# A change to a kernel

A Trainium2 kernel in Tile. Each change is traced through the code before it is run; then its result is given, and at the end why.

## The inputs

From the reference program:

~~~python
D_MODEL = 2048
BATCH = 1
SEQ = 256
DEPTH = 1
GLA_HEADS = 4
GLA_DK = D_MODEL // 8
GLA_DV = D_MODEL // 4
GLA_KEY_W = GLA_HEADS * GLA_DK
GLA_VAL_W = GLA_HEADS * GLA_DV
GLA_GATE_RANK = 16
GLA_GATE_TAU = 16.0
GLA_CHUNK = 64
CONV_CH = D_MODEL
CONV_WIDTH = 31
FFN_HIDDEN = (8 * D_MODEL + 3 * 256 - 1) // (3 * 256) * 256
RMS_EPS = 1e-6
LN_EPS = 1e-5
IN_SPLITS = (GLA_KEY_W, GLA_KEY_W, GLA_VAL_W, GLA_VAL_W, GLA_GATE_RANK, 2 * CONV_CH, 2 * D_MODEL)
IN_W = sum(IN_SPLITS)
kernel_name = 'hybrid_gla_conformer_conv_gated_merge'
_drawn_inputs = setup_inputs
def setup_inputs(seed: int = 0) -> dict:
    key = jax.random.key(seed)
    ks = jax.random.split(key, 19)
    L = DEPTH
    def nrm(k, shape, scale):
        return jax.random.normal(k, shape, jnp.float32) * scale
    return {
        'x': nrm(ks[0], (BATCH, SEQ, D_MODEL), 1.0),
        'norm_mix': 1.0 + nrm(ks[1], (L, D_MODEL), 0.02),
        'w_in': nrm(ks[2], (L, D_MODEL, IN_W), D_MODEL ** -0.5),
        'w_alpha2': nrm(ks[3], (L, GLA_GATE_RANK, GLA_KEY_W), GLA_GATE_RANK ** -0.5),
        'b_alpha2': nrm(ks[4], (L, GLA_KEY_W), 0.02),
        'gla_norm': 1.0 + nrm(ks[5], (L, GLA_VAL_W), 0.02),
        'w_o_gla': nrm(ks[6], (L, GLA_VAL_W, D_MODEL), GLA_VAL_W ** -0.5),
        'conv_w': nrm(ks[7], (L, CONV_WIDTH, CONV_CH), CONV_WIDTH ** -0.5),
        'conv_b': nrm(ks[8], (L, CONV_CH), 0.02),
        'conv_norm_g': 1.0 + nrm(ks[9], (L, CONV_CH), 0.02),
        'conv_norm_b': nrm(ks[10], (L, CONV_CH), 0.02),
        'w_pw2': nrm(ks[11], (L, CONV_CH, D_MODEL), CONV_CH ** -0.5),
        'b_pw2': nrm(ks[12], (L, D_MODEL), 0.02),
        'w_out': nrm(ks[13], (L, D_MODEL, D_MODEL), D_MODEL ** -0.5),
        'norm_ffn': 1.0 + nrm(ks[14], (L, D_MODEL), 0.02),
        'w_gate': nrm(ks[15], (L, D_MODEL, FFN_HIDDEN), D_MODEL ** -0.5),
        'w_up': nrm(ks[16], (L, D_MODEL, FFN_HIDDEN), D_MODEL ** -0.5),
        'w_down': nrm(ks[17], (L, FFN_HIDDEN, D_MODEL), FFN_HIDDEN ** -0.5),
        'norm_final': 1.0 + nrm(ks[18], (D_MODEL,), 0.02),
    }
def setup_inputs(seed=0):
    import zlib
    import numpy as np
    out = dict(_drawn_inputs(seed))
    spreads = {}
    factors = {'norm_mix': 3.376,
     'b_alpha2': 8.0,
     'gla_norm': 8.0,
     'conv_b': 16.455,
     'conv_norm_g': 56.408,
     'conv_norm_b': 62.876,
     'b_pw2': 42.136,
     'norm_ffn': 11.474,
     'norm_final': 8.073}
    for name, (base, spread) in spreads.items():
        noise = np.random.default_rng([zlib.crc32(name.encode()), seed]).standard_normal(out[name].shape)
        drawn = base * np.exp(spread * noise) if base else spread * noise
        out[name] = __import__('jax').numpy.asarray(drawn.astype(out[name].dtype))
    for name, factor in factors.items():
        out[name] = (out[name] * factor).astype(out[name].dtype)
    return out
~~~

## The kernel

This version passes the check below.

~~~python
from contextlib import ExitStack, nullcontext
from collections import deque
import concourse.bass as bass
from concourse import mybir
from concourse.masks import make_identity
from concourse._compat import with_exitstack
F32 = mybir.dt.float32
F32R = mybir.dt.float32r
AF = mybir.ActivationFunctionType
ALU = mybir.AluOpType
P = 128
T = 256
D = 2048
KT = D // P
HID = 5632
HT = HID // P
CW = 31
H = 4
NB = 512
Q0, K0, V0, R0, A0, U0, G0, GA0, GB0 = 0, 1024, 2048, 4096, 6144, 6160, 8208, 10256, 12304
P_MIX, P_CB, P_LG, P_LB, P_PB, P_GN, P_NF, P_BA = [i * 16 for i in range(8)]
LOOK = 4
RAW = 3
NA = 44
NPERS = 16
NF = 38
NX = 6
SEVEN = (3, 7)
NS = 8
WARM = 10
BUD, BG, BO = 1.22, 0.95, 1.05
@with_exitstack
def trunk(ctx: ExitStack, tc, xT, par, convw, ws, wal2, nfin, out):
    nc = tc.nc
    cpool = ctx.enter_context(tc.tile_pool(name="cpool", bufs=1))
    pers = ctx.enter_context(tc.tile_pool(name="pers", bufs=NPERS))
    wpool = ctx.enter_context(tc.tile_pool(name="wpool", bufs=LOOK + 1))
    dpool = ctx.enter_context(tc.tile_pool(name="dpool", bufs=1, space=bass.MemoryType.DRAM))
    mx = ExitStack()
    apool = mx.enter_context(tc.tile_pool(name="apool", bufs=NA, reuse_waits="tile"))
    tpool = mx.enter_context(tc.tile_pool(name="tpool", bufs=8, reuse_waits="tile"))
    ffn = {}
    pacc = ctx.enter_context(tc.tile_pool(name="pacc", bufs=8, space=bass.MemoryType.PSUM))
    uid = [0]
    def nm(s):
        uid[0] += 1
        return f"{s}_{uid[0]}"
    def atile(shape, dt=F32, s="a"):
        if ffn:
            return ffn["f"].tile(shape, dt, tag="f", name=nm(s))
        return apool.tile(shape, dt, tag="a", name=nm(s))
    def ttile(s="t"):
        if ffn:
            return atile([P, T], F32, s)
        return tpool.tile([P, T], F32, tag="t", name=nm(s))
    def ptile(dt=F32, s="p"):
        return pers.tile([P, NB], dt, tag="p", name=nm(s))
    def misc(shape=(P, 512)):
        return pacc.tile(list(shape), F32, tag="acc", name=nm("m"))
    v, sc, pe = nc.vector, nc.scalar, nc.tensor
    pr = cpool.tile([P, 8 * 16], F32, tag="pr", name="pr")
    nc.scalar.dma_start(pr, par)
    ones = cpool.tile([P, P], F32, tag="ones", name="ones")
    v.memset(ones, 1.0 / D)
    onesh = cpool.tile([P, P], F32, tag="onesh", name="onesh")
    v.memset(onesh, 1.0 / 512)
    eps6 = cpool.tile([P, 1], F32, tag="eps6", name="eps6")
    v.memset(eps6, 1e-6)
    eps5 = cpool.tile([P, 1], F32, tag="eps5", name="eps5")
    v.memset(eps5, 1e-5)
    ident = cpool.tile([P, P], F32, tag="ident", name="ident")
    make_identity(nc, ident)
    warm = misc()
    for i in range(WARM):
        pe.matmul(warm[:, 0:P], lhsT=ones, rhs=ones, start=True, stop=True)
    cw = cpool.tile([P, KT, CW], F32, tag="cw", name="cw")
    wa = []
    alr = cpool.tile([16, T], F32, tag="alr", name="alr")
    rstd = cpool.tile([P, T], F32, tag="rstd", name="rstd")
    dummy = cpool.tile([P, 1], F32, tag="dummy", name="dummy")
    ss = cpool.tile([P, 2, 5], F32, tag="ss", name="ss")
    def pcol(off, i):
        return pr[:, off + i:off + i + 1]
    def split(dst, src):
        sc.copy(dst[:, 0:T], src)
        v.tensor_tensor(dst[:, T:2 * T], src, dst[:, 0:T].bitcast(F32), op=ALU.subtract)
    tick = [0]
    order = {}
    done = set()
    class Work:
        def __init__(self):
            self.steps, self.last = deque(), 0
        def add(self, cost, fn, delay=0):
            self.steps.append((cost, fn, delay))
        def mark(self, name):
            self.add(0.0, lambda: done.add(name))
        def ready(self):
            return self.steps and self.last + self.steps[0][2] <= tick[0]
        def step(self):
            cost, fn, _ = self.steps.popleft()
            with ExitStack() as es:
                for e in "vp":
                    if e in order:
                        es.enter_context(tc.issue_after(order[e]))
                fn()
            self.last = tick[0]
            return cost
        def drain(self, name):
            while name not in done:
                self.step()
    conv_w_, gla_w_ = Work(), Work()
    credit = [0.0]
    def pump(amount):
        tick[0] += 1
        credit[0] = min(credit[0] + amount, 3.0)
        while credit[0] > 0 and (gla_w_.ready() or conv_w_.ready()):
            q = gla_w_ if gla_w_.ready() else conv_w_
            credit[0] -= q.step()
    blocks = []
    def add_block(width, nk, form, xs, evac, before=None, budget=BUD):
        blocks.append(dict(width=width, nk=nk, form=form, xs=xs, evac=evac,
                           before=before, budget=budget))
    loads = []
    staged = {}
    nload = [0]
    raws = {}
    def load_next():
        i = nload[0]
        if i >= len(loads):
            half_ahead()
            return
        nload[0] += 1
        g, e, n, k, kp, width = loads[i]
        first = i < len(blocks[0]["chunks"])
        if 0 < i and first:
            x_load(k, kp)
        if first or e == 0:
            size = n if first else 2 * n
            raw = (atile([P, NB], s="raw") if kp == 1 else
                   wpool.tile([P, 4 * NB], F32, tag="raw", name=nm("raw"), bufs=RAW))
            with tc.issue_after(order["s"]) if "s" in order else nullcontext():
                d = nc.sync.dma_start(raw[:, 0:size], ws[g, :, e:e + size])
            raws["t"] = raw
            if i == 0:
                order["s"] = d.ins
        r0 = 0 if first else e
        r = raws["t"][:, r0:r0 + n]
        if i == 0:
            x_load(k, kp)
        hi, lo = (wpool.tile([P, kp, width], F32R, tag=t, name=nm(t)) for t in ("hi", "lo"))
        fl = lambda t: t.rearrange("p k n -> p (k n)")
        order["a"] = sc.copy(fl(hi), r).ins
        gs = [x_gain(j) for j in range(k, k + kp)] if first else []
        order["v"] = v.tensor_tensor(fl(lo), r, fl(hi).bitcast(F32), op=ALU.subtract).ins
        for x in gs:
            XU.append(atile([P, 2 * T], F32R, "xu"))
            with tc.issue_after(order["a"]), tc.issue_after(order["v"]):
                split(XU[-1], x)
        staged[i] = (hi, lo)
    def run_blocks():
        group = 0
        for b in blocks:
            b["first"] = len(loads)
            kp = 2 * NB // b["width"]
            b["chunks"] = [(k, kp) for k in range(0, b["nk"], kp)]
            if b is blocks[0]:
                b["chunks"] = [(k, 1) for k in range(NS)] + b["chunks"][NS // 2:]
            for k, kp in b["chunks"]:
                at = k * b["width"]
                loads.append((group + at // (4 * NB), at % (4 * NB), kp * b["width"], k, kp, b["width"]))
            group += b["nk"] * b["width"] // (4 * NB)
        for b in blocks:
            if b["before"]:
                b["before"]()
            nch = len(b["chunks"])
            nt = b["width"] // P if b["form"] != "A" else 2
            acc = {}
            def part(c, n):
                hi, lo = staged[b["first"] + c]
                if c == 0:
                    acc[n] = pacc.tile([P, NB], F32, tag="acc", name=nm("acc"))
                a = acc[n]
                k0, kp = b["chunks"][c]
                for kk in range(kp):
                    k = k0 + kk
                    st, en = k == 0, k == b["nk"] - 1
                    x = b["xs"]()[k]
                    if b["form"] == "A":
                        xh, xl = x[n] if isinstance(x, list) else (
                            x[:, i * T + n * P:i * T + (n + 1) * P] for i in range(2))
                        pe.matmul(a, lhsT=xh, rhs=hi[:, kk, :], start=st, stop=False)
                        pe.matmul(a, lhsT=xh, rhs=lo[:, kk, :], start=False, stop=False)
                        last = pe.matmul(a, lhsT=xl, rhs=hi[:, kk, :], start=False, stop=en)
                    else:
                        xh, xl = x[:, 0:T], x[:, T:2 * T]
                        wh = hi[:, kk, n * P:(n + 1) * P]
                        wl = lo[:, kk, n * P:(n + 1) * P]
                        if b["form"] == "M":
                            pe.matmul(a, lhsT=wh, rhs=x, start=st, stop=False)
                            last = pe.matmul(a[:, T:2 * T], lhsT=wl, rhs=xh, start=False, stop=en)
                        else:
                            a1 = a[:, 0:T]
                            pe.matmul(a1, lhsT=wh, rhs=xh, start=st, stop=False)
                            pe.matmul(a1, lhsT=wh, rhs=xl, start=False, stop=False)
                            last = pe.matmul(a1, lhsT=wl, rhs=xh, start=False, stop=en)
                order["p"] = last.ins
                if c == nch - 1:
                    b["evac"](n, acc.pop(n))
            for c in range(nch):
                while nload[0] + halves[0] <= b["first"] + c + LOOK:
                    load_next()
                for n in range(nt):
                    part(c, n)
                del staged[b["first"] + c]
                pump(b["budget"])
    def merged_sum(a, bias=None):
        t1 = ttile("ms")
        if bias is None:
            sc.copy(t1, a[:, 0:T])
        else:
            sc.activation(t1, a[:, 0:T], AF.Identity, bias=bias)
        t2 = ttile("mt")
        v.tensor_tensor(t2, a[:, T:2 * T], t1, op=ALU.add)
        return t2
    def rms_bcast(dst, acc_t, mat, eps):
        m = misc()
        pe.matmul(m[:, 0:T], lhsT=mat, rhs=acc_t, start=True, stop=True)
        s = ttile("rs")
        sc.activation(s, m[:, 0:T], AF.Sqrt, bias=eps)
        v.reciprocal(dst, s)
    xp = []
    XU = []
    X = []
    ssum = []
    def x_load(k0, kp):
        if k0 % 2 == 0:
            xp.append(atile([P, 2, T], s="x"))
        with tc.issue_after(order["s"]):
            d = nc.sync.dma_start(xp[-1][:, k0 % 2:k0 % 2 + kp, :], xT[:, k0:k0 + kp, :])
        order["s"] = d.ins
    def x_gain(k):
        g = ttile("xg")
        v.tensor_scalar(g, xp[k // 2][:, k % 2, :], pcol(P_MIX, k), None, op0=ALU.mult)
        return g
    def x_sq(i):
        def f():
            q = atile([P, 2, T], s="sq")
            sc.activation(q, xp[i], AF.Square)
            if ssum:
                o = atile([P, 2, T], s="ssum")
                v.tensor_tensor(o, ssum[-1], q, op=ALU.add)
                ssum.append(o)
            else:
                ssum.append(q)
        return f
    def x_fold():
        f = ttile("sf")
        v.tensor_tensor(f, ssum[-1][:, 0, :], ssum[-1][:, 1, :], op=ALU.add)
        ssum.append(f)
    def x_norm():
        for i in range(8):
            conv_w_.add(0.6, x_sq(i))
        conv_w_.add(0.4, x_fold)
        conv_w_.add(1.7, lambda: rms_bcast(rstd, ssum[-1], ones, eps6), 1)
        conv_w_.mark("rstd")
        with tc.issue_after(order["s"]):
            nc.sync.dma_start(cw, convw)
        for i in range(2):
            wa.append(atile([16, NB], s="wa"))
            nc.sync.dma_start(wa[i], wal2[:, i * NB:(i + 1) * NB])
        for k in range(KT):
            conv_w_.add(0.7, x_scaled(k))
        conv_w_.mark("x")
    def x_scaled(k):
        def f():
            s = ptile(F32R, "xs")
            t = ttile("xn")
            v.scalar_tensor_tensor(t, in0=xp[k // 2][:, k % 2, :], scalar=pcol(P_MIX, k), in1=rstd,
                                   op0=ALU.mult, op1=ALU.mult)
            split(s, t)
            X.append(s)
        return f
    U = {}
    YC = {}
    US = {}
    def u_tile(i):
        if i // 2 not in U:
            U[i // 2] = atile([P, 2, T], s="u")
        return U[i // 2][:, i % 2, :]
    NU = 2
    def val_evac(blk):
        def f(n, a):
            u = u_tile(4 * blk + n)
            sc.copy(u, a[:, 0:T])
            v.tensor_tensor(u, a[:, T:2 * T], u, op=ALU.add)
        return f
    def gate_evac(blk):
        def f(n, a):
            i = 4 * blk + n
            if blk == 0 and n == 0:
                conv_w_.drain("rstd")
            t = merged_sum(a)
            s = ttile("sg")
            if blk < NU:
                v.tensor_tensor(s, t, rstd, op=ALU.mult)
                sc.activation(s, s, AF.Sigmoid)
                v.tensor_tensor(s, s, rstd, op=ALU.mult)
            else:
                sc.activation(s, t, AF.Sigmoid)
            v.tensor_tensor(u_tile(i), u_tile(i), s, op=ALU.mult)
            if n % 2:
                conv(i // 2)
        return f
    def conv(p):
        def first(j):
            def f():
                if j == 0:
                    YC[p] = atile([P, 2, T], s="yc")
                i = 2 * p + j
                sc.activation(YC[p][:, j, :], u_tile(i), AF.Identity,
                              scale=cw[:, i, CW - 1:CW], bias=pcol(P_CB, i))
            return f
        def tap(d, j):
            def f():
                i = 2 * p + j
                y = YC[p][:, j, :]
                v.scalar_tensor_tensor(y[:, d:T], in0=u_tile(i)[:, 0:T - d],
                                       scalar=cw[:, i, CW - 1 - d:CW - d], in1=y[:, d:T],
                                       op0=ALU.mult, op1=ALU.add)
            return f
        conv_w_.add(0.0, first(0))
        conv_w_.add(0.0, first(1))
        for d in range(1, CW):
            for j in range(2):
                conv_w_.add(0.37, tap(d, j))
    def layernorm():
        tmp = {}
        mu = cpool.tile([P, T], F32, tag="mu", name="mu")
        rs = cpool.tile([P, T], F32, tag="lnrs", name="lnrs")
        def addup(src, i):
            def f():
                if i == 0:
                    return
                o = atile([P, 2, T], s="ls")
                v.tensor_tensor(o, tmp["s"] if i > 1 else src(0), src(i), op=ALU.add)
                tmp["s"] = o
            return f
        def fold():
            o = ttile("lf")
            v.tensor_tensor(o, tmp["s"][:, 0, :], tmp["s"][:, 1, :], op=ALU.add)
            tmp["f"] = o
        for i in range(8):
            conv_w_.add(0.6, addup(lambda j: YC[j], i))
        conv_w_.add(0.35, fold)
        def mean():
            m = misc()
            pe.matmul(m[:, 0:T], lhsT=ones, rhs=tmp["f"], start=True, stop=True)
            sc.copy(mu, m[:, 0:T])
        conv_w_.add(0, mean, 2)
        def center(i):
            def f():
                v.tensor_tensor(YC[i], YC[i], mu.unsqueeze(1).broadcast_to([P, 2, T]), op=ALU.subtract)
                q = atile([P, 2, T], s="lq")
                sc.activation(q, YC[i], AF.Square)
                tmp[i] = q
            return f
        for i in range(8):
            conv_w_.add(0.6, center(i))
            conv_w_.add(0.6, addup(lambda j: tmp[j], i))
        conv_w_.add(0.35, fold)
        conv_w_.add(1.7, lambda: rms_bcast(rs, tmp["f"], ones, eps5), 2)
        def scale(i):
            def f():
                v.tensor_tensor(YC[i], YC[i], rs.unsqueeze(1).broadcast_to([P, 2, T]), op=ALU.mult)
                for j in range(2):
                    t = 2 * i + j
                    s = ttile("us")
                    sc.activation(s, YC[i][:, j, :], AF.Silu, scale=pcol(P_LG, t), bias=pcol(P_LB, t))
                    US[t] = atile([P, 2 * T], F32R, "us")
                    split(US[t], s)
            return f
        for i in range(8):
            conv_w_.add(1.3, scale(i))
        conv_w_.mark("conv")
    QK = {}
    VT = {}
    SR = {}
    OG = {}
    def qk_evac(which, blk):
        def f_(n, a):
            h, j = (4 * blk + n) // 2, n % 2
            if j == 0:
                QK[which, h] = atile([P, 2, T], s=which)
            d = QK[which, h][:, j, :]
            f = 1.0 / 16 if which == "q" else 1.0
            sc.activation(d, a[:, 0:T], AF.Copy, scale=f)
            v.scalar_tensor_tensor(d, in0=a[:, T:2 * T], scalar=f, in1=d, op0=ALU.mult, op1=ALU.add)
        return f_
    def v_evac(h):
        def f(n, a):
            VT[h, n] = atile([P, NB], s="v")
            sc.copy(VT[h, n], a)
        return f
    def alr_evac(n, a):
        sc.copy(alr, a[0:16, 0:T])
    def pair_evac(store, fn, s, after=None):
        def mk(blk):
            def f(n, a):
                i = 4 * blk + n
                if i % 2 == 0:
                    store[i // 2] = atile([P, 2, T], s=s)
                sc.activation(store[i // 2][:, i % 2, :], merged_sum(a), fn)
                if after and n == 3:
                    after(blk)
            return f
        return mk
    ST = [dict() for _ in range(H)]
    def c4(t):
        return t.rearrange("p j (c s) -> p (j c) s", s=64)
    def gla_att(h):
        st = ST[h]
        def z():
            m = misc()
            st["m"] = m
            for j in range(2):
                i = 2 * h + j
                pe.matmul(m[:, j * T:(j + 1) * T], lhsT=wa[i // 4][:, i % 4 * P:(i % 4 + 1) * P],
                          rhs=alr, start=True, stop=True)
        def decay():
            mn = atile([P, 2, T], s="mn")
            ab = atile([P, 2, T], s="ab")
            m = st.pop("m")
            for j in range(2):
                i = 2 * h + j
                mj = m[:, j * T:(j + 1) * T]
                sc.activation(ab[:, j, :], mj, AF.Abs, bias=pcol(P_BA, i))
                v.tensor_scalar(mn[:, j, :], mj, pcol(P_BA, i), 0.0, op0=ALU.add, op1=ALU.min)
            sc.activation(ab, ab, AF.Exp, scale=-1.0)
            sc.activation(ab, ab, AF.Ln, bias=1.0)
            st.update(b=mn, ab=ab)
        def decay2():
            v.tensor_tensor(st["b"], st["b"], st.pop("ab"), op=ALU.subtract)
        def cum(d):
            def f():
                o = atile([P, 2, T], s="cs")
                a_, o_ = c4(st["b"]), c4(o)
                sc.copy(o_[:, :, 0:d], a_[:, :, 0:d])
                v.tensor_tensor(o_[:, :, d:64], a_[:, :, d:64], a_[:, :, 0:64 - d], op=ALU.add)
                st["b"] = o
            return f
        def keys():
            b = st.pop("b")
            eb = atile([P, 2, T], s="eb")
            sc.activation(eb, b, AF.Exp, scale=1.0 / 16)
            en = atile([P, 2, 2, 64], s="en")
            odd = b.rearrange("p j (c h s) -> p j c h s", h=2, s=64)[:, :, :, 1, :]
            for j in range(2):
                sc.activation(en[:, j], odd[:, j], AF.Exp, scale=-1.0 / 16)
            df = atile([P, 2, T], s="df")
            v.tensor_tensor(c4(df), c4(b)[:, :, 63:64].broadcast_to([P, 8, 64]), c4(b), op=ALU.subtract)
            st.update(eb=eb, en=en, df=df)
        def keys2():
            df = st.pop("df")
            dk = atile([P, 2, T], s="dk")
            sc.activation(dk, df, AF.Exp, scale=1.0 / 16)
            dq = atile([P, 2, 2, 64], s="dq")
            even = df.rearrange("p j (c h s) -> p j c h s", h=2, s=64)[:, :, :, 0, :]
            for j in range(2):
                sc.activation(dq[:, j], even[:, j], AF.Exp, scale=-1.0 / 16)
            st.update(dk=dk, dq=dq, qs=[], ks=[])
        def queries(j):
            def f():
                eb, q = (t[:, j, :].rearrange("p (c s) -> p c s", s=64) for t in (st["eb"], QK["q", h]))
                dq = st["dq"][:, j]
                a = atile([P, 6, 64], s="qs")
                v.tensor_tensor(a[:, 0:4:2, :], q[:, 0::2, :], dq, op=ALU.mult)
                v.tensor_tensor(a[:, 1:4:2, :], q[:, 1::2, :], eb[:, 1::2, :], op=ALU.mult)
                v.tensor_tensor(a[:, 4, :], q[:, 2, :], eb[:, 2, :], op=ALU.mult)
                v.tensor_scalar(a[:, 5, :], a[:, 3, :], eb[:, 2, 63:64], None, op0=ALU.mult)
                st["qs"].append(a)
            return f
        def prods(j):
            def f():
                eb, dk, k = (t[:, j, :].rearrange("p (c s) -> p c s", s=64)
                             for t in (st["eb"], st["dk"], QK["k", h]))
                en = st["en"][:, j]
                a = atile([P, 6, 64], s="ks")
                v.tensor_tensor(a[:, 0::4, :], k[:, 0::2, :], dk[:, 0::2, :], op=ALU.mult)
                v.tensor_tensor(a[:, 1::4, :], k[:, 1::2, :], en, op=ALU.mult)
                v.tensor_tensor(a[:, 3, :], k[:, 1, :], dk[:, 1, :], op=ALU.mult)
                v.tensor_scalar(a[:, 2, :], a[:, 0, :], eb[:, 1, 63:64], None, op0=ALU.mult)
                st["ks"].append(a)
            return f
        def att():
            m = misc()
            qs, ks = st.pop("qs"), st.pop("ks")
            for c, ko, qo in ((0, 0, 0), (1, 4, 2), (2, 2, 4)):
                for j in range(2):
                    pe.matmul(m[:, c * P:(c + 1) * P], lhsT=ks[j][:, ko:ko + 2, :],
                              rhs=qs[j][:, qo:qo + 2, :], start=j == 0, stop=j == 1)
            raw = atile([P, 3 * P], s="at")
            sc.copy(raw, m[:, 0:3 * P])
            two = raw[:, 0:2 * P].rearrange("p (a b) -> p a b", a=2)
            nc.gpsimd.affine_select(out=two, in_=two, pattern=[[0, 2], [1, P]], compare_op=ALU.is_ge,
                                    fill=0.0, base=0, channel_multiplier=-1)
            st["at"] = raw
            for x in ("eb", "en", "dk", "dq"):
                st.pop(x)
        gla_w_.add(0.0, z, 1)
        gla_w_.add(0.7, decay, 1)
        gla_w_.add(0.6, decay2, 1)
        for d in (1, 2, 4, 8, 16, 32):
            gla_w_.add(0.6, cum(d), 1)
        gla_w_.add(0.6, keys, 1)
        gla_w_.add(0.0, keys2, 1)
        gla_w_.add(0.7, queries(0), 1)
        gla_w_.add(0.7, queries(1), 1)
        gla_w_.add(0.7, prods(0), 1)
        gla_w_.add(0.7, prods(1), 1)
        gla_w_.add(0.0, att, 2)
    def gla_out(h):
        st = ST[h]
        def outp(pp):
            def f():
                at = st["at"]
                m = misc()
                for q in range(2):
                    e = 2 * pp + q
                    es = slice(e * P, (e + 1) * P)
                    o = m[:, q * T:(q + 1) * T]
                    pe.matmul(o[:, 0:P], lhsT=VT[h, 0][:, es], rhs=at[:, 0:P], start=True, stop=True)
                    pe.matmul(o[:, P:T], lhsT=VT[h, 0][:, es], rhs=at[:, 2 * P:3 * P], start=True, stop=False)
                    pe.matmul(o[:, P:T], lhsT=VT[h, 1][:, es], rhs=at[:, P:2 * P], start=False, stop=True)
                t = atile([P, 2, T], s="o")
                sc.copy(t.rearrange("p a b -> p (a b)"), m)
                q_ = atile([P, 2, T], s="oq")
                sc.activation(q_, t, AF.Square)
                st["o", pp], st["q", pp] = t, q_
            return f
        def add():
            s2 = atile([P, 2, T], s="os")
            v.tensor_tensor(s2, st.pop(("q", 0)), st.pop(("q", 1)), op=ALU.add)
            s1 = ttile("of")
            v.tensor_tensor(s1, s2[:, 0, :], s2[:, 1, :], op=ALU.add)
            st["s1"] = s1
        def norm():
            r = atile([P, T], s="orr")
            rms_bcast(r, st.pop("s1"), onesh, eps6)
            st["r"] = r
        gla_w_.add(0.0, outp(0), 2)
        gla_w_.add(0.0, outp(1), 1)
        gla_w_.add(1.0, add, 1)
        gla_w_.add(1.7, norm, 1)
    def gla_gate(h):
        st = ST[h]
        def gate(e):
            def f():
                i = 4 * h + e
                t = ttile("og")
                v.scalar_tensor_tensor(t, in0=st["o", e // 2][:, e % 2, :], scalar=pcol(P_GN, i),
                                       in1=SR[i // 2][:, i % 2, :], op0=ALU.mult, op1=ALU.mult)
                t2 = ttile("og2")
                v.tensor_tensor(t2, t, st["r"], op=ALU.mult)
                OG[i] = atile([P, 2 * T], F32R, "ogs")
                split(OG[i], t2)
            return f
        for e in range(4):
            gla_w_.add(1.0, gate(e), 1)
        gla_w_.mark(("gla", h))
    SGA, SGB = {}, {}
    MG = {}
    XR = {}
    H2 = {}
    Y2 = []
    HS = {}
    GT = {}
    HTK = {}
    sums = {}
    def o_evac(blk):
        def f(n, a):
            i = 4 * blk + n
            t = merged_sum(a)
            g = SGA[i // 2][:, i % 2, :]
            v.tensor_tensor(g, t, g, op=ALU.mult)
        return f
    def pw_evac(blk):
        def f(n, a):
            i = 4 * blk + n
            t = merged_sum(a, pcol(P_PB, i))
            u = ttile("mg")
            v.tensor_tensor(u, t, SGB[i // 2][:, i % 2, :], op=ALU.mult)
            w = ttile("mg2")
            v.tensor_tensor(w, u, SGA[i // 2][:, i % 2, :], op=ALU.add)
            MG[i] = ptile(F32R, "mgs")
            split(MG[i], w)
        return f
    def out_before(blk):
        def f():
            if blk == 0:
                mx.close()
                es = ctx.enter_context
                ffn["f"] = es(tc.tile_pool(name="fpool", bufs=NF, reuse_waits="tile"))
                ffn["x"] = es(tc.tile_pool(name="xpool", bufs=NX, reuse_waits="tile"))
            for i in range(2 * blk, 2 * blk + 2):
                XR[i] = atile([P, 2, T], s="xr")
                nc.sync.dma_start(XR[i], xT[:, 2 * i:2 * i + 2, :])
        return f
    def out_evac(blk):
        def f(n, a):
            i = 4 * blk + n
            t = merged_sum(a)
            if i % 2 == 0:
                H2[i // 2] = atile([P, 2, T], s="h2")
            h = H2[i // 2][:, i % 2, :]
            v.tensor_tensor(h, t, XR[i // 2][:, i % 2, :], op=ALU.add)
            if i % 2 == 0:
                YP[i // 2] = atile([P, 2, T], s="yp")
            y = YP[i // 2][:, i % 2, :]
            v.tensor_scalar(y, h, pcol(P_NF, i), None, op0=ALU.mult)
            s = atile([P, 2 * T], F32R, "y2s")
            split(s, y)
            Y2.append(s)
            if i % 2 == 1:
                token_sums(i // 2, YP.pop(i // 2))
                q = atile([P, 2, T], s="hq")
                sc.activation(q, H2[i // 2], AF.Square)
                if i > 1:
                    o = atile([P, 2, T], s="hss")
                    v.tensor_tensor(o, sums["h"], q, op=ALU.add)
                    q = o
                sums["h"] = q
            if i == 15:
                fo = ttile("hf")
                v.tensor_tensor(fo, sums["h"][:, 0, :], sums["h"][:, 1, :], op=ALU.add)
                sums["f"] = fo
        return f
    r2 = cpool.tile([P, 2], F32, tag="r2", name="r2")
    H0, H1 = slice(0, P), slice(P, T)
    YP, SY, DY = {}, {}, {}
    HSV, HSD = {}, {}
    kp = tc.keep_in_program_order
    def token_sums(p, y):
        if p in SEVEN:
            f = atile([P, 4, P], s="sf")
            v.tensor_tensor(f[:, 0], y[:, 0, H1], y[:, 1, H1], op=ALU.subtract)
            v.tensor_tensor(f[:, 1], f[:, 0], y[:, 0, H0], op=ALU.subtract)
            v.tensor_tensor(f[:, 2], y[:, 0, H0], y[:, 0, H1], op=ALU.subtract)
            v.tensor_tensor(f[:, 3], y[:, 1, H0], f[:, 1], op=ALU.add)
            SY[p] = [atile([P, 4, P], F32R, "sy") for _ in range(2)]
            hi, lo = SY[p]
        else:
            f = atile([P, 2, P], s="df")
            v.tensor_tensor(f, y[:, :, H0], y[:, :, H1], op=ALU.subtract)
            DY[p] = atile([P, 2, 2, P], F32R, "dy")
            hi, lo = DY[p][:, 0], DY[p][:, 1]
        sc.copy(hi, f)
        v.tensor_tensor(lo, f, hi.bitcast(F32), op=ALU.subtract)
    gu = [("gu", b, p, "S" if p in SEVEN else "P") for b in range(11) for p in range(8)]
    HORDER = [9, 10] + list(range(9))
    dn = [("dn", q, p, "D") for q in range(2) for p in range(22)]
    steps = gu + dn
    halves = [0]
    prepared = {}
    g0 = [0]
    vt = dict(d=0.0, p=0.0)
    def wsrc(i):
        what, b, p, _ = steps[i]
        if what == "gu":
            return [(g0[0] + 8 * b + 4 * n + p // 2, p % 2 * 2 * NB) for n in range(2)]
        k2 = 2 * HORDER[p // 2] + p % 2
        return [(g0[0] + 88 + 11 * (2 * b + n) + k2 // 2, k2 % 2 * 2 * NB) for n in range(2)]
    def wt(tag):
        return wpool.tile([P, 2, NB], F32R, tag=tag, name=nm(tag))
    def xt(s, dt=F32R):
        return ffn["x"].tile([P, 2, NB], dt, tag="x", name=nm(s))
    def cast(dst, src):
        kp(sc.copy(dst, src))
    def sub(dst, src, hi):
        kp(v.tensor_tensor(dst, src, hi.bitcast(F32), op=ALU.subtract))
    def step_ops(i):
        kind = steps[i][3]
        w = prepared[i] = {}
        def load():
            raw = w["raw"] = wpool.tile([P, 2, 2, NB], F32, tag="raw", name=nm("raw"), bufs=RAW)
            for n, (g, at) in enumerate(wsrc(i)):
                kp(nc.sync.dma_start(raw[:, n], ws[g, :, at:at + 2 * NB].rearrange("p (k n) -> p k n", k=2)))
        def hi_of(key, src, tile):
            def f():
                w[key] = [tile("hi"), None]
                cast(w[key][0], src())
            return f
        def lo_of(key, src, tile):
            def f():
                hi = w[key][0]
                w[key][1] = tile("lo")
                sub(w[key][1], src(), hi)
            return f
        r = lambda n: lambda: w["raw"][:, n]
        if kind != "S":
            return [(0, "s", 0, load)] + [op for h in range(2) for op in
                                          ((h, "a", 0, hi_of(h, r(h), wt)), (h, "d", 1.224, lo_of(h, r(h), wt)))]
        def t13():
            raw = w["raw"]
            t = w["t"] = xt("t13", F32)
            fl = raw.rearrange("p a k n -> p (a k) n")
            kp(v.tensor_tensor(t, fl[:, 0::3], raw[:, 1, 0:1].broadcast_to([P, 2, NB]), op=ALU.add))
        def t2():
            raw = w["raw"]
            kp(v.tensor_tensor(raw[:, 1, 0], w["t"][:, 1], raw[:, 0, 0], op=ALU.add))
        def t4():
            raw = w["raw"]
            kp(v.tensor_tensor(w["t"][:, 0], raw[:, 1, 0], raw[:, 0, 1], op=ALU.add))
        def hi4():
            t = w["t4"] = xt("t4")
            cast(t[:, 0], w["t"][:, 0])
        def lo4():
            sub(w["t4"][:, 1], w["t"][:, 0], w["t4"][:, 0])
            del w["t"]
        tt = lambda: w["t"]
        return [(0, "s", 0, load), (0, "a", 0, hi_of(0, r(0), wt)), (0, "d", 1.224, t13),
                (0, "a", 0, hi_of("t13", tt, xt)), (0, "d", 1.224, lo_of(0, r(0), wt)), (0, "d", 0.684, t2),
                (1, "a", 0, hi_of(1, r(1), wt)), (1, "d", 1.224, lo_of("t13", tt, xt)), (1, "d", 0.684, t4),
                (1, "a", 0, hi4), (1, "d", 1.224, lo_of(1, r(1), wt)), (1, "d", 0.684, lo4)]
    todo = deque()
    listed = [0]
    def fill():
        if len(todo) < 8 and listed[0] < len(steps):
            i = listed[0]
            listed[0] += 1
            todo.extend((2 * i + h, e, c, f) for h, e, c, f in step_ops(i))
    def next_prep(upto):
        fill()
        if not todo or todo[0][0] > upto:
            return False
        vector = False
        while todo and todo[0][0] <= upto and not (vector and todo[0][1] == "d"):
            _, e, cost, f = todo.popleft()
            f()
            vt["d"] += cost
            vector = vector or e == "d"
            fill()
        return True
    def half_ahead():
        while next_prep(halves[0]):
            pass
        halves[0] += 1
    def y_op(k, t):
        return [Y2[k][:, i * T + t * P:i * T + (t + 1) * P] for i in range(2)]
    def products(i):
        what, b, p, kind = steps[i]
        w = prepared[i]
        half = lambda key, j: [t[:, j] for t in w[key]]
        if what == "dn":
            hb = HORDER[p // 2]
            out = []
            for t in range(2):
                for n in range(2):
                    prs = []
                    for j in range(2):
                        jj = slice((p % 2 * 2 + j) * P, (p % 2 * 2 + j + 1) * P)
                        prs.append(([x[:, jj] for x in HSV[hb, t]], half(n, j)))
                    out.append(((t, n), prs))
            return out
        k0, k1 = 2 * p, 2 * p + 1
        if kind == "P":
            dd = [[DY[p][:, i, j] for i in range(2)] for j in range(2)]
            return [(2, [(y_op(k0 + j, 0), half(0, j)) for j in range(2)]),
                    (4, [(y_op(k0 + j, 1), half(0, j)) for j in range(2)]),
                    (5, [(y_op(k0 + j, 1), half(1, j)) for j in range(2)]),
                    (3, [(dd[j], half(1, j)) for j in range(2)])]
        s = [[t[:, j] for t in SY[p]] for j in range(4)]
        t4 = [w["t4"][:, 0], w["t4"][:, 1]]
        return [(1, [(y_op(k0, 0), half(0, 0))]),
                (6, [(s[1], half(1, 0))]),
                (7, [(s[2], half("t13", 1))]),
                (2, [(y_op(k1, 0), half(0, 1))]),
                (4, [(y_op(k1, 1), t4)]),
                (5, [(s[0], half("t13", 0))]),
                (3, [(s[3], half(1, 1))])]
    evac = deque()
    turns = deque()
    def pump_d():
        while vt["d"] < vt["p"]:
            if evac and evac[0][0] <= vt["d"]:
                _, cost, f = evac.popleft()
                vt["d"] += cost
                f()
            elif next_prep(2 * cur[0] + 4):
                pass
            elif evac and evac[0][0] <= vt["p"]:
                vt["d"] = max(vt["d"], evac[0][0])
            else:
                vt["d"] = vt["p"]
    cur = [0]
    def turn(ready, f):
        turns.append((ready, 0.45, f))
    def later(cost, f, wait=0.0):
        evac.append((vt["p"] + wait, cost, f))
    def gu_evac(blk):
        e = {}
        def new(key):
            e[key] = atile([P, NB], s=key)
            return e[key]
        tt = lambda dst, x, y, op=ALU.add: kp(v.tensor_tensor(dst, x, y, op=op))
        def silu(t, n):
            kp(sc.activation(t, t, AF.Silu, scale=r2[:, n:n + 1]))
        def b1(a):
            kp(sc.copy(new("s"), a))
        def b6(a):
            tt(new("u2"), a, e["s"])
        def b7(a):
            tt(new("u3"), a, e["u2"])
        def b2(a):
            tt(e["s"], a, e["s"])
            silu(e["s"], 0)
        def b4(a):
            tt(new("g"), a, e["u3"])
            silu(e["g"], 1)
        def b5(a):
            tt(e["u3"], a, e["u3"], ALU.subtract)
            tt(e["u2"], a, e["u2"], ALU.subtract)
        def gated(key, g, n):
            x = e[key]
            kp(v.scalar_tensor_tensor(x, in0=x, scalar=r2[:, n:n + 1], in1=e[g], op0=ALU.mult, op1=ALU.mult))
            back(blk, n, x)
        def b3(a):
            tt(e["u2"], a, e["u2"])
        def done_bank(b, a):
            if b == 1:
                b1(a)
            elif b == 5:
                later(1.4, lambda: b5(a))
            elif b == 3:
                later(0.7, lambda: b3(a))
                later(0.7, lambda: gated("u3", "g", 1))
                later(0.7, lambda: gated("u2", "s", 0))
            else:
                later(0.7, lambda: {6: b6, 7: b7, 2: b2, 4: b4}[b](a))
        return done_bank
    def back(blk, n, x):
        st = {}
        def t():
            m = misc()
            for j in range(4):
                kp(pe.transpose(m[:, j * P:(j + 1) * P], x[:, j * P:(j + 1) * P], ident))
            later(0.7, lambda: cut(m), 0.2)
        def cut(m):
            hi, lo = HSV[blk, n] = ptile(F32R, "hsh"), ptile(F32R, "hsl")
            cast(hi, m)
            sub(lo, m, hi)
            if blk not in HORDER[:2]:
                d = HSD[blk, n] = dpool.tile([2, P, NB], F32, tag=f"hs{blk}{n}", name=nm("hsd"))
                for z, q in enumerate((hi, lo)):
                    nc.gpsimd.dma_start(d[z], q.bitcast(F32))
        turn(vt["p"] + 4.0, t)
    def reload(blk):
        for n in range(2):
            if blk == 8:
                h = xt("hr")
                hi, lo = h[:, 0], h[:, 1]
            else:
                hi, lo = (atile([P, NB], F32R, "hr") for _ in range(2))
            for z, q in enumerate((hi, lo)):
                kp(nc.sync.dma_start(q.bitcast(F32), HSD[blk, n][z]))
            HSV[blk, n] = (hi, lo)
    def h2_norm():
        m = misc()
        for h in range(2):
            kp(pe.matmul(m[:, h:h + 1], lhsT=sums["f"][:, h * P:(h + 1) * P], rhs=ones[:, 0:1],
                         start=True, stop=True))
        s = cpool.tile([P, 2], F32, tag="r2s", name="r2s")
        kp(sc.activation(s, m[:, 0:2], AF.Sqrt, bias=eps6))
        later(0.2, lambda: kp(v.reciprocal(r2, s)), 0.5)
    def h2_turn(th, nb):
        def f():
            m = misc()
            for q in range(4):
                i = 4 * nb + q
                kp(pe.transpose(m[:, q * P:(q + 1) * P], H2[i // 2][:, i % 2, th * P:(th + 1) * P], ident))
            HTK[th, nb] = ptile(s="htk")
            kp(sc.copy(HTK[th, nb], m))
        return f
    NFT = {}
    def dn_evac(q):
        def add(t, nb, a, p0=0, p1=NB, c=None):
            h = HTK[t, nb]
            kp(v.tensor_tensor(h[:, p0:p1], a[:, p0:p1], h[:, p0:p1], op=ALU.add))
            sq = atile([P, NB], s="dq")
            c = nb if c is None else c
            kp(sc.activation(sq[:, p0:p1], h[:, p0:p1], AF.Square, accum_out=ss[:, t, c:c + 1]))
        def scaled(t, nb):
            h = HTK[t, nb]
            kp(v.tensor_tensor(h, h, NFT[nb], op=ALU.mult))
        def final(t, a):
            add(t, 3, a, 0, 256, 3)
            add(t, 3, a, 256, 512, 4)
            s1 = cpool.tile([P, 1], F32, tag=f"s1{t}", name=nm("s1"))
            kp(v.reduce_sum(s1, ss[:, t, :], axis=mybir.AxisListType.X))
            s2 = cpool.tile([P, 1], F32, tag=f"s2{t}", name=nm("s2"))
            kp(sc.activation(s2, s1, AF.Sqrt, scale=1.0 / D, bias=eps6))
            s3 = cpool.tile([P, 1], F32, tag=f"s3{t}", name=nm("s3"))
            kp(v.reciprocal(s3, s2))
            for m in (0, 1, 3, 2):
                o = atile([P, NB], s="fin")
                if m % 3:
                    kp(sc.mul(o, HTK[t, m], s3))
                elif m == 3:
                    kp(v.scalar_tensor_tensor(o, in0=HTK[t, 3], scalar=s3, in1=NFT[3], op0=ALU.mult,
                                              op1=ALU.mult))
                else:
                    kp(v.tensor_scalar(o, HTK[t, m], s3, None, op0=ALU.mult))
                kp(nc.sync.dma_start(out[t * P:(t + 1) * P, m * NB:(m + 1) * NB], o))
        def done_bank(b, a):
            t, n = b
            nb = 2 * q + n
            if nb == 3:
                later(1.5, lambda: final(t, a))
            else:
                later(0.7, lambda: add(t, nb, a))
                later(0.7, lambda: scaled(t, nb))
        return done_bank
    def run_ffn():
        for r, (f, c) in enumerate([(h2_norm, 0.25)] + [(h2_turn(th, nb), 0.45) for th in range(2) for nb in range(4)]):
            turns.append((14.0 + 2.5 * r, c, f))
        uses = {}
        for i, (what, b, p, kind) in enumerate(steps):
            for bank in ({"S": (1, 6, 7, 2, 4, 5, 3), "P": (2, 4, 5, 3)}.get(kind) or
                         [(t, n) for t in range(2) for n in range(2)]):
                uses.setdefault((what, b, bank), []).append(i)
        acc, evacs = {}, {}
        i = 0
        while i < len(steps):
            now = [i, i + 1] if i == len(steps) - 2 else [i]
            cur[0] = i
            while next_prep(2 * now[-1] + 1):
                pass
            what, b, p, kind = steps[i]
            if what == "dn" and b == 0:
                if p == 0:
                    for z in range(2):
                        nf = xt("nf", F32)
                        for y in range(2):
                            NFT[2 * z + y] = nf[:, y]
                            kp(nc.sync.dma_start(nf[:, y], nfin[(2 * z + y) * NB:(2 * z + y + 1) * NB]
                                                 .partition_broadcast(P)))
                    Y2.clear(), SY.clear(), DY.clear()
                if p < 9:
                    reload(HORDER[2 + p])
            if what == "dn" and (b, p) == (1, 4):
                kp(sc.activation(dummy, eps6, AF.Sqrt))
            if (what, b) not in evacs:
                evacs[what, b] = (gu_evac if what == "gu" else dn_evac)(b)
            groups = [products(j) for j in now]
            for z in range(len(groups[0])):
                while turns and turns[0][0] <= vt["p"]:
                    _, cost, f = turns.popleft()
                    vt["p"] += cost
                    f()
                for j, g in zip(now, groups):
                    bank, prs = g[z]
                    u = uses[what, b, bank]
                    if j == u[0]:
                        acc[bank] = misc()
                    a = acc[bank]
                    for q, ((xh, xl), (wh, wl)) in enumerate(prs):
                        st, en = j == u[0] and q == 0, j == u[-1] and q == len(prs) - 1
                        kp(pe.matmul(a, lhsT=xh, rhs=wh, start=st, stop=False))
                        kp(pe.matmul(a, lhsT=xh, rhs=wl, start=False, stop=False))
                        kp(pe.matmul(a, lhsT=xl, rhs=wh, start=False, stop=en))
                        vt["p"] += 0.682
                    if j == u[-1]:
                        evacs[what, b](bank, acc.pop(bank))
                pump_d()
            for j in now:
                del prepared[j]
            i += len(now)
        while evac:
            evac.popleft()[2]()
    xu = lambda: XU
    xx = lambda: X
    def b_scaled():
        conv_w_.drain("x")
        xp.clear()
        XU.clear()
        ssum.clear()
    for blk in range(4):
        src = xu if blk < NU else xx
        add_block(NB, KT, "M", src, val_evac(blk),
                  before=b_scaled if blk == NU else None, budget=0.0 if blk == 0 else BG)
        add_block(NB, KT, "M", src, gate_evac(blk),
                  before=x_norm if blk == 0 else None, budget=BG)
    add_block(P, KT, "S", xx, alr_evac)
    for blk in range(2):
        add_block(NB, KT, "M", xx, qk_evac("k", blk))
    for blk in range(2):
        add_block(NB, KT, "M", xx, qk_evac("q", blk))
    def att_all():
        for h in range(H):
            gla_att(h)
    for h in range(4):
        add_block(NB, KT, "A", xx, v_evac(h), before=att_all if h == 0 else None)
    rk = pair_evac(SR, AF.Silu, "sr", after=lambda h: (gla_out(h), gla_gate(h)))
    for blk in range(4):
        add_block(NB, KT, "M", xx, rk(blk))
    ga = pair_evac(SGA, AF.Sigmoid, "sga")
    for blk in range(4):
        add_block(NB, KT, "M", xx, ga(blk), before=layernorm if blk == 0 else None)
    gb = pair_evac(SGB, AF.Sigmoid, "sgb")
    for blk in range(4):
        add_block(NB, KT, "M", xx, gb(blk))
    for blk in range(4):
        add_block(NB, KT, "M", lambda: OG, o_evac(blk),
                  before=(lambda: gla_w_.drain(("gla", 3))) if blk == 0 else None, budget=BO)
    for blk in range(4):
        add_block(NB, KT, "M", lambda: US, pw_evac(blk),
                  before=(lambda: conv_w_.drain("conv")) if blk == 0 else None)
    for blk in range(4):
        add_block(NB, KT, "M", lambda: MG, out_evac(blk), before=out_before(blk))
    g0[0] = sum(b["nk"] * b["width"] for b in blocks) // (4 * NB)
    run_blocks()
    run_ffn()
def kernel(**inputs):
    import numpy as _np
    import concourse.bacc as _bacc
    import concourse.tile as _tile
    from concourse import mybir as _mybir
    from concourse.bass_utils import run_bass_kernel_spmd as _run
    a = {k: _np.asarray(w) for k, w in inputs.items()}
    cols = lambda w: w.reshape(-1, P).T
    par = _np.concatenate([cols(a[n][0]) for n in (
        "norm_mix", "conv_b", "conv_norm_g", "conv_norm_b", "b_pw2", "gla_norm", "norm_ffn", "b_alpha2")]
        + [cols(a["b_alpha2"][0])], axis=1)
    def pack(name, cols, width=NB):
        w = a[name][0]
        for c in cols:
            k = 4 * NB // width
            b = w[:, c:c + width].reshape(-1, k, P, width).transpose(0, 2, 1, 3)
            packed.append(b.reshape(-1, P, 4 * NB))
    def span(c, n):
        return range(c, c + n, NB)
    packed = []
    for c in range(0, D, NB):
        pack("w_in", (U0 + c, G0 + c))
    pack("w_in", (A0,), P)
    for c, n in ((K0, 1024), (Q0, 1024), (V0, D), (R0, D), (GA0, D), (GB0, D)):
        pack("w_in", span(c, n))
    for name in ("w_o_gla", "w_pw2", "w_out"):
        pack(name, span(0, D))
    for c in range(0, HID, NB):
        pack("w_gate", (c,))
        pack("w_up", (c,))
    pack("w_down", span(0, D))
    feeds = {
        "xT": a["x"][0].T.reshape(KT, P, T).transpose(1, 0, 2),
        "par": par,
        "convw": a["conv_w"][0].T.reshape(KT, P, CW).transpose(1, 0, 2),
        "weights": _np.concatenate(packed),
        "w_alpha2": a["w_alpha2"][0],
        "norm_final": a["norm_final"],
    }
    nc = _bacc.Bacc("TRN2", target_bir_lowering=False, num_devices=1)
    arrays, args = {}, []
    for name, w in feeds.items():
        w = _np.ascontiguousarray(w)
        arrays[f"in_{name}_dram"] = w
        args.append(nc.dram_tensor(f"in_{name}_dram", w.shape, _mybir.dt.from_np(w.dtype),
                                   kind="ExternalInput").ap())
    args.append(nc.dram_tensor("out_0_dram", (T, D), _mybir.dt.float32, kind="ExternalOutput").ap())
    with _tile.TileContext(nc) as tc:
        trunk(tc, *args)
    r = _run(nc, [arrays], core_ids=[0])
    return r.results[0]["out_0_dram"].reshape(1, T, D)
~~~

## The check

Each version is built for the chip and then run in the instruction-level simulator with its race detector on. The run must end, and the outputs must be finite and agree with the reference within bounds. A version can fail by a data race, a semaphore race, a deadlock, NaN or inf, wrong values, a read of memory that it has not written, or a refusal by the build. The simulator fills memory that was never written with NaN and refuses most reads of bytes that still belong to an earlier tile. Tile gives a tile its slot at its first write; tiles of one tag take their slots in the order in which the code first writes them, while other ready work may be reordered; a deadlock over slots is found when the kernel is built.

## Change 1, to the kernel above

~~~diff
--- before.py
+++ after.py
@@ -25,7 +25,7 @@
 NPERS = 16
 NF = 38
 NX = 6
-SEVEN = (3, 7)
+SEVEN = [(7,)] + [(2, 7), (2, 4, 7)] * 5
 NS = 8
 WARM = 10
 BUD, BG, BO = 1.22, 0.95, 1.05
@@ -609,8 +609,9 @@
         def f(n, a):
             i = 4 * blk + n
             t = merged_sum(a)
-            if i % 2 == 0:
-                H2[i // 2] = atile([P, 2, T], s="h2")
+            if i % 4 == 0:
+                h2 = ffn["x"].tile([P, 4, T], F32, tag="x", name=nm("h2"))
+                H2[i // 2], H2[i // 2 + 1] = h2[:, 0:2], h2[:, 2:4]
             h = H2[i // 2][:, i % 2, :]
             v.tensor_tensor(h, t, XR[i // 2][:, i % 2, :], op=ALU.add)
             if i % 2 == 0:
@@ -640,22 +641,25 @@
     HSV, HSD = {}, {}
     kp = tc.keep_in_program_order
     def token_sums(p, y):
-        if p in SEVEN:
+        kinds = {k for w, _, q, k in gu if q == p}
+        parts = []
+        if "S" in kinds:
             f = atile([P, 4, P], s="sf")
             v.tensor_tensor(f[:, 0], y[:, 0, H1], y[:, 1, H1], op=ALU.subtract)
             v.tensor_tensor(f[:, 1], f[:, 0], y[:, 0, H0], op=ALU.subtract)
             v.tensor_tensor(f[:, 2], y[:, 0, H0], y[:, 0, H1], op=ALU.subtract)
             v.tensor_tensor(f[:, 3], y[:, 1, H0], f[:, 1], op=ALU.add)
             SY[p] = [atile([P, 4, P], F32R, "sy") for _ in range(2)]
-            hi, lo = SY[p]
-        else:
+            parts.append((f, *SY[p]))
+        if "P" in kinds:
             f = atile([P, 2, P], s="df")
             v.tensor_tensor(f, y[:, :, H0], y[:, :, H1], op=ALU.subtract)
             DY[p] = atile([P, 2, 2, P], F32R, "dy")
-            hi, lo = DY[p][:, 0], DY[p][:, 1]
-        sc.copy(hi, f)
-        v.tensor_tensor(lo, f, hi.bitcast(F32), op=ALU.subtract)
-    gu = [("gu", b, p, "S" if p in SEVEN else "P") for b in range(11) for p in range(8)]
+            parts.append((f, DY[p][:, 0], DY[p][:, 1]))
+        for f, hi, lo in parts:
+            sc.copy(hi, f)
+            v.tensor_tensor(lo, f, hi.bitcast(F32), op=ALU.subtract)
+    gu = [("gu", b, p, "S" if p in SEVEN[b] else "P") for b in range(11) for p in range(8)]
     HORDER = [9, 10] + list(range(9))
     dn = [("dn", q, p, "D") for q in range(2) for p in range(22)]
     steps = gu + dn
@@ -785,13 +789,14 @@
                 _, cost, f = evac.popleft()
                 vt["d"] += cost
                 f()
-            elif next_prep(2 * cur[0] + 4):
+            elif next_prep(2 * cur[0] + 4 + freed[0]):
                 pass
             elif evac and evac[0][0] <= vt["p"]:
                 vt["d"] = max(vt["d"], evac[0][0])
             else:
                 vt["d"] = vt["p"]
     cur = [0]
+    freed = [0]
     def turn(ready, f):
         turns.append((ready, 0.45, f))
     def later(cost, f, wait=0.0):
@@ -827,7 +832,7 @@
             tt(e["u2"], a, e["u2"])
         def done_bank(b, a):
             if b == 1:
-                b1(a)
+                later(0.0, lambda: b1(a))
             elif b == 5:
                 later(1.4, lambda: b5(a))
             elif b == 3:
@@ -921,7 +926,7 @@
         return done_bank
     def run_ffn():
         for r, (f, c) in enumerate([(h2_norm, 0.25)] + [(h2_turn(th, nb), 0.45) for th in range(2) for nb in range(4)]):
-            turns.append((14.0 + 2.5 * r, c, f))
+            turns.append((11.0 + 1.8 * r, c, f))
         uses = {}
         for i, (what, b, p, kind) in enumerate(steps):
             for bank in ({"S": (1, 6, 7, 2, 4, 5, 3), "P": (2, 4, 5, 3)}.get(kind) or
@@ -951,7 +956,10 @@
             if (what, b) not in evacs:
                 evacs[what, b] = (gu_evac if what == "gu" else dn_evac)(b)
             groups = [products(j) for j in now]
+            freed[0] = 0
             for z in range(len(groups[0])):
+                if kind != "D":
+                    freed[0] = int(z >= (4 if kind == "S" else 2))
                 while turns and turns[0][0] <= vt["p"]:
                     _, cost, f = turns.popleft()
                     vt["p"] += cost
~~~

### Trace

1. Hunks in order.
 - `SEVEN` becomes a list of 11 tuples: `(7,)` for block 0, `(2, 7)` for odd blocks, `(2, 4, 7)` for even blocks from 2 on.
 - `out_evac`: H2 moves from eight "f" tiles to four `[P, 4, T]` tiles of tag "x" (`NX = 6`).
 - `token_sums`: may build SY, DY or both for a pair; `gu` indexes `SEVEN[b]`.
 - `pump_d`: the prepare limit gains `freed[0]`; `freed` is a new list.
 - `b1` goes through `later(0.0, ...)`.
 - Turns start at 11.0 + 1.8r instead of 14.0 + 2.5r.
 - `run_ffn`: `freed` is 0 at step start, and 1 from z = 4 (kind S) or z = 2 (kind P).

2. Names and indices. The list has 1 + 2·5 = 11 entries, so `SEVEN[b]` covers b = 0..10. No printed `p in SEVEN` is left over. `token_sums` reads `gu`, assigned after the def but before `run_blocks()`, so it is bound. Kinds per pair: p = 7 is S in all blocks; p = 2 and 4 have both; 0, 1, 3, 5, 6 are P only. So SY exists for 2, 4, 7 and DY for 0..6, and `products` asks for nothing else.

3. H2 views. For blk, n = 0 gives i = 4·blk, so `i % 4 == 0` creates the tile and fills H2[2blk] and H2[2blk+1]. n = 0..3 write the four T-wide quarters. The Square reads `H2[i // 2]` only at odd i, after both halves are written. `ffn["x"]` exists from `out_before(0)`. The tile is 4·256·4 = 4096 bytes, equal to `[P, 2, NB]` in F32, so the slot size stays.

4. Question: do four H2 slots starve the S preparations? An S step takes four x tiles: "t13", its hi, its lo, and "t4". The first S step is 7, halves 14 and 15. The limit `2 * cur[0] + 4 + freed[0]` is 13 at most at cur = 4, and 14 at cur = 5. `run_blocks` leaves `halves` at 4, so only steps 0 and 1 are prepared before. A P step adds 8·0.682 = 5.456 to `vt["p"]`, so step 5 starts at 27.28 or later. The last turn is ready at 11 + 1.8·8 = 25.4, and turns are popped before each z. So all H2 transposes are emitted before any x tile of step 7. The question closes on `turns[0][0] <= vt["p"]`.

5. Question: do S steps 2 and 4 of an even block exceed six x slots? When step p2 runs, its "t" is spent and it holds three (hi, lo, t4). Step p4's half 0 (limit 2·cur+4) adds "t" and hi: five. Its half 1 needs 2·cur+5, so z ≥ 4; lo is the sixth. Its `xt("t4")` is the seventh, needing a release. The p2 product at z = 4 is `(4, [(y_op(k1, 1), t4)])`, the only PE reader of p2's t4, and `pump_d()` is called after those matmuls. So the slot's readers are already emitted. Pairs 4 and 7, or 7 and the next 2, are three steps apart, while the look-ahead reaches two steps. At "dn", two "nf" and two "hr" tiles follow the last S step. No cycle.

6. Question: does `freed` overrun the five hi and five lo slots of `wpool`? Halves 2cur..2cur+4 fill five. Half 2cur+5 takes the slot of half 2cur. Kind P reads `half(0, j)` at z = 0 and 1, so z ≥ 2 is after. Kind S reads `half(0, 0)` at z = 0 and `half(0, 1)` at z = 3, so z ≥ 4 is after. The raw tile for step cur+3 belongs to half 2cur+6, still outside the limit, so RAW = 3 holds. In D steps `freed` stays 0. Closed by `int(z >= (4 if kind == "S" else 2))`.

7. PSUM banks. In block b ≥ 1, banks 2, 4, 5, 3 open at p0, and 1, 6, 7 open at p2 and stay to p7: seven of eight. Transposes of the previous block use `misc`. By hand with T = start of an S step p7: b6, b7, b2, b4, b5 follow each bank, b3 and both `gated` come in the next step at vp about T+7.5, and their turns become ready at about T+11.5, inside p1. The two cuts come at z = 1 and 2 of p1, so both misc banks are given up by emitted readers before p2 opens 1, 6, 7. A second misc bank late would wait only on a cut that does not need it. At step p0, banks 1, 6, 7 have emitted readers before the second new bank is asked for.

8. `b1` deferred: `evac` is a FIFO and bank 1 ends at z = 0 of p7, bank 6 at z = 1. So `new("s")` is written before `b6` reads `e["s"]`. The lambda binds its own `a`. In block 0, bank 1 has a single use (step 7), with start on the first and stop on the last matmul of its three. The Trainium skill's PSUM page has the first matmul of a group clear the written bits of the whole bank per quadrant; each accumulator is a whole bank of its own, so no group clears another.

9. Question: is `HSV[10, n]` set before `products(90)` looks it up, given heavier vector work? Per S step the preparation costs 4·1.224 + 3·0.684 = 6.948, per P step 2.448. Block 10 costs 5·2.448 + 3·6.948 + 6.3 = 39.4 against PE about 42.5. Tracing from step 79: block 9's cuts fall in step 81, step 82 is prepared at its start, 84 is finished in step 83, and 87 in step 86 with vd near vp. So step 87 starts without arrears; the gated ops fall in step 88, the turns at z = 1 of step 89, the cuts at z = 1 and 2 of step 89. Step 90 finds the key. The margin is about one z, yet the printed costs are deterministic.

10. "f" pool: lasting tiles are 16 Y2 + 6 SY + 7 DY = 29, against 16 + 4 + 6 + 8 H2 = 34 at the end of the out blocks before. During gu nine slots remain for the four tiles s, u2, u3, g per block; these are created at p7 and released within two steps. The reload tiles at "dn", four each for blocks 0 to 7, wait on matmuls already emitted. `token_sums` with both kinds adds sf, two SY, df, DY, with every wait on earlier code.

11. Early turns: `h2_norm` at 11.0 reads `sums["f"]`, set at i = 15 of the out blocks. `r2` is written at step 2 or 3, before the first `silu` in step 7. HTK tiles take `pers` slots of MG, whose readers are all emitted.

12. Values: banks combine linearly, so which pairs use seven products is free, provided bank 1, 6, 7 end in p7, which holds in every block. One more pair in eight adds sums of tokens and weights, still hi/lo split in three products; the rounding growth is small.

13. Weighing: no fault was met. The riskiest new access is the seventh x tile of step p4 while p2 runs, closed by the z ≥ 4 gate after the t4 matmuls. Next is the shared use of x by H2, closed by the turn times. The forecast is a pass; the remaining doubt lies in slot order and the tight HSV timing.

Verdict before the run: it passes the check (chance of passing: 85 in 100).

### Result

The version passed the check. It also gave the right result on a Trainium2 chip.

## Why change 1 passed

A near version deadlocked:

~~~text
DeadlockException: Deadlock detected!
Tile raw_1754_9518 (needed by I-9519, InstDMACopy from kernel.py::689) is waiting for a slot of tag 'raw' of pool 'wpool' (bufs=3); all of that tag's slots are held by raw_1731_9409, raw_1736_9426, raw_1745_9484.
[cut]
~~~

From that version to this one:

~~~diff
--- before.py
+++ after.py
@@ -24,7 +24,7 @@
 NA = 44
 NPERS = 16
-NF = 36
-NX = 7
-SEVEN = ((3, 7), (3, 7))
+NF = 38
+NX = 6
+SEVEN = [(7,)] + [(2, 7), (2, 4, 7)] * 5
 NS = 8
 WARM = 10
@@ -610,6 +610,7 @@
             i = 4 * blk + n
             t = merged_sum(a)
-            if i % 2 == 0:
-                H2[i // 2] = atile([P, 2, T], s="h2")
+            if i % 4 == 0:
+                h2 = ffn["x"].tile([P, 4, T], F32, tag="x", name=nm("h2"))
+                H2[i // 2], H2[i // 2 + 1] = h2[:, 0:2], h2[:, 2:4]
             h = H2[i // 2][:, i % 2, :]
             v.tensor_tensor(h, t, XR[i // 2][:, i % 2, :], op=ALU.add)
@@ -641,7 +642,7 @@
     kp = tc.keep_in_program_order
     def token_sums(p, y):
-        kinds = [p in z for z in SEVEN]
+        kinds = {k for w, _, q, k in gu if q == p}
         parts = []
-        if any(kinds):
+        if "S" in kinds:
             f = atile([P, 4, P], s="sf")
             v.tensor_tensor(f[:, 0], y[:, 0, H1], y[:, 1, H1], op=ALU.subtract)
@@ -651,5 +652,5 @@
             SY[p] = [atile([P, 4, P], F32R, "sy") for _ in range(2)]
             parts.append((f, *SY[p]))
-        if not all(kinds):
+        if "P" in kinds:
             f = atile([P, 2, P], s="df")
             v.tensor_tensor(f, y[:, :, H0], y[:, :, H1], op=ALU.subtract)
@@ -659,5 +660,5 @@
             sc.copy(hi, f)
             v.tensor_tensor(lo, f, hi.bitcast(F32), op=ALU.subtract)
-    gu = [("gu", b, p, "S" if p in SEVEN[b % 2] else "P") for b in range(11) for p in range(8)]
+    gu = [("gu", b, p, "S" if p in SEVEN[b] else "P") for b in range(11) for p in range(8)]
     HORDER = [9, 10] + list(range(9))
     dn = [("dn", q, p, "D") for q in range(2) for p in range(22)]
@@ -926,5 +927,5 @@
     def run_ffn():
         for r, (f, c) in enumerate([(h2_norm, 0.25)] + [(h2_turn(th, nb), 0.45) for th in range(2) for nb in range(4)]):
-            turns.append((14.0 + 2.5 * r, c, f))
+            turns.append((11.0 + 1.8 * r, c, f))
         uses = {}
         for i, (what, b, p, kind) in enumerate(steps):
@@ -959,5 +960,5 @@
             for z in range(len(groups[0])):
                 if kind != "D":
-                    freed[0] = 0
+                    freed[0] = int(z >= (4 if kind == "S" else 2))
                 while turns and turns[0][0] <= vt["p"]:
                     _, cost, f = turns.popleft()
~~~

The easiest place to break is the "f" pool at the end of the out blocks. Pair 7's squares need three temporaries together: the old `sums["h"]`, `hq`, and the new `hss`.

In the near version both `SEVEN` tuples are equal, so the lasting "f" tiles are 16 Y2 + 4 SY + 6 DY + 8 H2 = 34. With three temporaries that is 37, against `NF = 36`. H2 slots come free only through the `h2_turn` transposes, kept in program order behind `h2_norm`, which needs the blocked sum.

The message fits, though its cut text names no "f" tile. By a count of `nm` calls the held raws are most likely those of steps 2, 3 and 4, and the waiting load step 5's. Steps 0 and 1 are cast before the last evacuation. Step 2's `sub` likely stands behind the stuck add on the vector queue, so its raw is never released.

This version takes H2 from `ffn["x"].tile([P, 4, T]...)`, leaving 16 + 6 + 7 = 29 lasting tiles, 32 with the temporaries, under `NF = 38`. Left in "f", H2 would make 37 + 3 = 40 (not run). The rule, from the code and message: lasting tiles plus simultaneous temporaries must fit the tag's `bufs`.

The trace in hindsight. The forecast was right. Step 10 came closest: it counts 29 lasting "f" tiles against 34, but never adds the three squares live together at pair 7, which is the sum that killed the near version. Step 4 soundly closes the price of the move, four H2 slots in "x".

Step 9 is false in "Block 10 costs 5·2.448 + 3·6.948 + 6.3 = 39.4": it leaves out the two 0.7 cuts while counting their turns on the PE side. The value is 40.8, still under 42.5. Its "cuts at z = 1 and 2 of step 89" is also off: by the printed costs both cuts come at z = 1, so the margin before step 90 is two z, not one.

The pass settles the doubts over slot order and the `HSV[10, n]` key. Steps 7 and 9 rested partly on estimated times.

To carry over. When a change adds lasting tiles to a shared tag or moves them out of it, add the short-lived tiles live at the fullest moment, and check that whatever would free a slot is not queued behind the instruction that needs it.
